# A change to a kernel

A Trainium2 kernel in raw Bass. Each change is traced through the code before it is run; then its result is given, and at the end why.

## The inputs

From the reference program:

~~~python
D_MODEL = 1024
BATCH = 1
SEQ = 512
DEPTH = 1
D_PLE = 256
RWKV_WIDTH = D_MODEL // 2
RWKV_HEAD = 64
RWKV_HEADS = RWKV_WIDTH // RWKV_HEAD
DECAY_LORA = 64
AAA_LORA = 64
GATE_LORA = 128
GN_EPS = RWKV_HEAD * 1e-5
DIFF_WIDTH = D_MODEL // 2
DIFF_HEADS = 4
DIFF_HEAD_DIM = DIFF_WIDTH // DIFF_HEADS // 2
SUBLN_EPS = 1e-5
Q_BLOCK = 128
D_FF = 4 * D_MODEL
NORM_EPS = 1e-6
RWKV_COLS = 3 * RWKV_WIDTH + DECAY_LORA + AAA_LORA + GATE_LORA
ATTN_COLS = 3 * DIFF_WIDTH
GATE_COLS = 2 * D_MODEL
IN_COLS = RWKV_COLS + ATTN_COLS + GATE_COLS
PLE_DIM = 256
EPS = 1e-6
GLA_HEADS = 4
GLA_DK = D_MODEL // 2 // GLA_HEADS
GLA_DV = D_MODEL // GLA_HEADS
GLA_RANK = 16
GLA_TAU = 16.0
GLA_CHUNK = 64
GLA_QK_W = GLA_HEADS * GLA_DK
GLA_V_W = GLA_HEADS * GLA_DV
ATT_GROUPS = ((128, 1), (512, 4), (2048, 16))
ATT_HEADS_PER_GROUP = 4
ATT_HEAD_DIM = 128
N_ATT_GROUPS = len(ATT_GROUPS)
N_ATT_HEADS = N_ATT_GROUPS * ATT_HEADS_PER_GROUP
ATT_W = ATT_HEADS_PER_GROUP * ATT_HEAD_DIM
def setup_inputs(seed=0):
    out = dict(first_inputs(seed))
    for name, value in second_inputs(seed + 1).items():
        if name != "x":
            out[name + "_2"] = value
    return out
def setup_inputs(seed=0):
    import zlib
    import numpy as np
    out = dict(_drawn_inputs(seed))
    spreads = {}
    factors = {'rwkv_w2': 8.0,
     'rwkv_a0': 3.804,
     'rwkv_a2': 4.272,
     'rwkv_k_k': 6.357,
     'rwkv_k_a': 3.326,
     'rwkv_lnx_w': 3.485,
     'rwkv_lnx_b': 8.0,
     'lam_k1': 2.745,
     'lam_k2': 4.305,
     'norm_ple_g': 7.851,
     'ln1_2': 4.016,
     'b_a_2': 3.345,
     'gla_gn_2': 22.068,
     'ln2_2': 12.078,
     'ln3_2': 200.0,
     'ln_f_2': 22.675,
     'p_2': 8.0,
     'w_pp_2': 8.0,
     'w_pg_2': 8.0,
     'rel_bias_2': 6.071}
    for name, (base, spread) in spreads.items():
        noise = np.random.default_rng([zlib.crc32(name.encode()), seed]).standard_normal(out[name].shape)
        drawn = base * np.exp(spread * noise) if base else spread * noise
        out[name] = jnp.asarray(drawn.astype(out[name].dtype))
    for name, factor in factors.items():
        out[name] = (out[name] * factor).astype(out[name].dtype)
    return out
~~~

## The kernel

This version passes the check below. Parts that the changes do not touch are left out, as marked.

~~~python
from contextlib import ExitStack
import numpy as np
import concourse.bass as bass
from concourse import mybir
ACT = mybir.ActivationFunctionType
ALU = mybir.AluOpType
AXX = mybir.AxisListType.X
F32 = mybir.dt.float32
F32R = mybir.dt.float32r
U32 = mybir.dt.uint32
S = 512
D = 1024
# ... lines 13 to 21 left out
P_CONST, P_SMALL, P_SCAN, P_LNW, P_ACC, P_SQ, P_RST, P_RST2, P_T = 0, 1, 2, 3, 4, 5, 6, 7, 8
# ... lines 23 to 33 left out
def constants():
# ... lines 35 to 46 left out
    c = dict(c_ident=np.eye(128), c_masks=np.stack([strict, incl]), c_causal=t[:, None] <= t[None, :], c_alibi=alibi, c_rel=rel)
# ... lines 48 to 62 left out
class Noted:
    def __init__(self, notes):
        self.notes = notes
    def then_inc(self, sem, n):
        self.notes.append(("inc", sem.name, n))
class Stream:
# ... lines 69 to 71 left out
    def wait_ge(self, *events):
        for sem, value in events:
            if self.e is None:
                self.notes.append(("wait", sem, value))
            elif value and self.met.get(sem.name, 0) < value:
                self.met[sem.name] = value
                self.e.wait_ge(sem, value)
    def put(self, ns, call, table=None):
        if self.e is None:
            self.notes.append(("op", ns, table))
            return Noted(self.notes)
        return call(self.e)
    def dma_start(self, out, in_):
        if self.e is None:
            self.notes.append(("dma", self.dma_ns, 4 * int(np.prod(in_.shape))))
            return Noted(self.notes)
        return self.e.dma_start(out, in_)
# ... lines 89 to 108 left out
class Vector(Stream):
# ... lines 110 to 130 left out
    def add_max(self, out, a, b, top):
        return self.put(self.ns(a), lambda e: e.tensor_tensor_reduce(out, a, b, 1.0, NEG, ALU.add, ALU.max, top))
# ... lines 133 to 136 left out
class Pool(Vector):
    base, rate, last = 100, 1 / 3.5, None
    def mark(self, s, *keys):
        up = s.up(*keys)
# ... lines 141 to 144 left out
    def dma_add(self, out, in_):
        if self.e is None:
            self.notes.append(("dma", self.dma_ns, 8 * int(np.prod(in_.shape))))
# ... lines 148 to 154 left out
    def up(self, *keys):
        self.n += 1
        self.k.note(keys, self.sem, self.n)
        return self.sem, 1
    def up16(self, *keys):
        self.n += 16
        self.k.note(keys, self.sem, self.n)
        return self.sem, 16
# ... lines 163 to 168 left out
class Kernel:
# ... lines 170 to 173 left out
        self.pe, self.dv, self.ac = Tensor(196, 60), Vector(140, 60), Scalar(142, 450)
        self.pl, self.sp = Pool(60, 1040), Stream(60, 450)
# ... lines 176 to 179 left out
        self.chunks, self.units, self.need, self.need_lo, self.bank, self.bank_after = [], [], {}, {}, {}, {}
# ... lines 181 to 188 left out
    def sig(self, name):
        if name not in self.sigs:
            self.sigs[name] = Sig(self, self.ctx.enter_context(self.nc.semaphore("s_" + name)))
        return self.sigs[name]
# ... lines 193 to 196 left out
    def at(self, *key):
        if self.rehearsing:
            return key, None
        return self.ev[key]
    def page(self, name, page, shape, dtype=F32, off=0):
        self.names += 1
        return self.nc.alloc_sbuf_tensor_at(f"{name}_{self.names}", shape, dtype, offset=BASE + PAGE * page + off)
    def m(self, name, page, shape, dtype=F32, off=0):
        return self.page(name, P_M + page, shape, dtype, off)
    def small(self, name, *shape):
        n = -(-int(np.prod(shape)) // 8) * 8
        page = 0 if self.smalls[0] + n <= 512 else 1
        t = self.page(name, (P_SMALL, P_END)[page], [128] + list(shape), F32, 4 * self.smalls[page])
        self.smalls[page] += n
        assert self.smalls[page] <= (512, 472)[page]
# ... lines 212 to 222 left out
    def fixed_tiles(self):
        self.ident = self.page("ident", P_CONST, [128, 128])
        self.mask2 = self.page("mask2", P_CONST, [128, 2, 128], off=512)
        self.strict, self.incl = self.mask2[:, 0, :], self.mask2[:, 1, :]
        self.causal = self.page("causal", P_CONST, [128, 128], off=512)
        self.ones = self.page("ones", P_CONST, [128, 128], off=1536)
        self.pvt = self.small("pvt", 112)
        self.scan = self.page("scan", P_SCAN, [128, 512])
        self.lnw = self.page("lnw", P_LNW, [128, 512])
        self.T = [self.page("T", P_T + i, [128, 512]) for i in range(3)]
        self.SQ, self.ACC2 = self.page("SQ", P_SQ, [128, 512]), self.page("ACC2", P_SQ, [128, 512])
        self.ACC = self.page("ACC", P_ACC, [128, 512])
        self.RST, self.RST2 = self.page("RST", P_RST, [128, 512]), self.page("RST2", P_RST2, [128, 512])
        self.SQ2 = self.page("SQ2", P_RST2, [128, 512])
        self.AH, self.AL = self.page("AH", P_SQ, [128, 512], F32R), self.page("AL", P_RST, [128, 512], F32R)
        self.XH, self.XL = self.page("XH", P_XH, [128, 8, 512], F32R), self.page("XL", P_XL, [128, 8, 512], F32R)
        self.XT = self.page("XT", P_XT, [128, 8, 512])
        self.raw = [self.page("raw", P_RAW + 4 * i, [128, 2048]) for i in range(NRAW)]
        self.wh = [self.page("wh", P_WH + 2 * i, [128, 1024], F32R) for i in range(NW)]
        self.wl = [self.page("wl", P_WL + 2 * i, [128, 1024], F32R) for i in range(NW)]
# ... lines 243 to 247 left out
    def chunk(self, w, k0, nk, c0, ncol):
        ci = len(self.chunks)
        raw = self.raw[ci % NRAW][:, 0:nk * ncol].rearrange("p (k n) -> p k n", k=nk)
        self.chunks.append(dict(w=w, k0=k0, nk=nk, c0=c0, ncol=ncol, raw=raw))
        return ci
    def unit(self, src, kk, nn, ready, ci=None, rows=False):
# ... lines 254 to 259 left out
        self.units.append(dict(i=ui, src=src, hi=hi, lo=lo, both=both, kk=kk, nn=nn, ready=ready))
# ... lines 261 to 276 left out
        sp = self.sp
# ... lines 278 to 288 left out
        ac = self.ac
# ... lines 290 to 299 left out
        dv = self.dv
# ... lines 301 to 312 left out
        self.bank[key] = self.ps[b]
# ... lines 314 to 320 left out
        pe, bank = self.pe, self.bank[key]
# ... lines 322 to 337 left out
        pe, bank = self.pe, self.bank[key]
# ... lines 339 to 408 left out
    def pe_dense(self, s):
# ... lines 410 to 419 left out
        self.ring, self.last_use[2] = (0, 1), [("mx", 3, 3, 1)]
# ... lines 421 to 600 left out
        sp, a = self.sp, self.a
# ... lines 602 to 620 left out
        sp, a = self.sp, self.a
# ... lines 622 to 630 left out
    def pe_begin(self, s):
# ... lines 632 to 648 left out
        yield from self.pe_spread(s, "rst0", self.T[2], self.ps[5], ("begin", 5))
# ... lines 650 to 653 left out
    def dv_begin(self, s):
        dv = self.dv
# ... lines 656 to 679 left out
        yield from self.dv_spread(s, "rst0", self.rs, self.T[2])
# ... lines 681 to 702 left out
    def ac_begin(self, s):
        ac, a = self.ac, self.a
# ... lines 705 to 713 left out
        yield from self.ac_spread(s, "rst0", self.RST, self.ps[5])
# ... lines 715 to 717 left out
    def pl_begin(self, s):
# ... lines 719 to 721 left out
        pl.power(self.rs[:, :], self.ms[:, :], self.mhalf[:, 0:4]).then_inc(*pl.mark(s, ("rs", "rst0")))
    def ac_x(self, s):
        ac = self.ac
# ... lines 725 to 729 left out
        dv = self.dv
# ... lines 731 to 742 left out
        ac = self.ac
# ... lines 744 to 747 left out
    def pl_keep(self, s):
        pl = self.pl
        for f in range(8):
            yield
            pl.wait_ge(self.at("begin", f), *([self.at("chunk", 2)] if f else []))
            pl.dma_start(self.scr_x[f], self.XT[:, f, :]).then_inc(*self.sig(f"spill{f}").up16(("scrx", f)))
    def dv_spread(self, s, name, vec, dg):
        dv = self.dv
# ... lines 756 to 761 left out
        pe.wait_ge(self.at("dg", name), self.at(*free))
        for j in range(4):
            i = pe.transpose(bank[:, 128 * j:128 * j + 128], dg[:, 128 * j:128 * j + 128], self.ident[:, :])
        i.then_inc(*s.up(("spT", name)))
    def ac_spread(self, s, name, out, bank, *free):
        ac = self.ac
        yield
        ac.wait_ge(self.at("spT", name), *[self.at(*f) for f in free])
        ac.copy(out[:, :], bank[:, :]).then_inc(*s.up((name,)))
    SEQ = [("rw", 0), ("rw", 1), ("av", 0), ("aqk", 0), ("ga", 0), ("ga", 1), ("aqk", 1), ("ga", 2), ("ga", 3)]
    RW = [12, 13, 0, 1, 4, 5, 8, 9, 2, 3, 6, 7, 10, 11]
    def block1_tiles(self):
        m, page, small, scratch = self.m, self.page, self.small, self.scratch
        self.AR = [m("AR", 2 * i, [128, 2, 512]) for i in range(4)]
        self.BT = [m("BT", 8 + i, [128, 512]) for i in range(4)]
        self.KT = [m("KT", 12 + i, [128, 512]) for i in range(4)]
        self.V = [m("V", 16 + i, [128, 512]) for i in range(4)]
        self.GD, self.WA = m("GD", 20, [128, 512]), m("WA", 25, [128, 512])
        self.ND, self.NO = m("ND", 21, [128, 32, 32]), m("NO", 23, [128, 32, 32])
        self.UC = m("UC", 21, [128, 32, 32])
        self.LW, self.G2 = page("LW", P_SQ, [128, 512]), page("G2", P_RST2, [128, 512])
        self.BON, self.WC = small("BON", 4, 4, 2), small("WC", 4, 8)
        self.kn, self.rn = small("kn", 2, 8), small("rn", 2, 8)
        self.LS = [m("LS", 42 + i, [128, 512], F32R) for i in range(2)]
        self.LD = [m("LD", 44 + i, [128, 512], F32R) for i in range(2)]
        self.LL = m("LL", 46, [128, 512], F32R)
        self.prep_pages = [[m("prep_pages", 26 + 5 * p + x, [128, 512]) for x in range(5)] for p in range(2)]
        self.prep_dg = [self.T[2], self.SQ]
        self.rw_dst = {12: self.WA[:, :], 13: self.GD[:, :]}
        for i in range(4):
            self.rw_dst.update({i: self.AR[i][:, 1, :], 4 + i: self.KT[i][:, :], 8 + i: self.V[i][:, :]})
        self.scr_n, self.scr_u = scratch("scr_n", (32, 4, 32, 32)), scratch("scr_u", (32, 4, 32, 32))
        self.IN, self.IU, self.IW = m("IN", 26, [128, 32, 32]), m("IU", 28, [128, 32, 32]), m("IW", 30, [128, 512])
        self.OAH = [m("OAH", 2 * i, [128, 512], F32R) for i in range(4)]
        self.OAL = [m("OAL", 8 + i, [128, 512], F32R) for i in range(4)]
        self.x["OA"] = [t[:, :] for t in self.OAH], [t[:, :] for t in self.OAL]
        self.W = []
        for p0, out in ((25, self.T[2]), (36, self.SQ)):
            pg = lambda name, n, shape: m(name, p0 + n, shape)
            b = dict(ARB=pg("ARB", 0, [128, 2, 2, 128]), AKR=pg("AKR", 1, [128, 2, 2, 2, 64]), BP=pg("BP", 2, [128, 2, 2, 128]), KP=pg("KP", 3, [128, 2, 2, 128]),
                     VT=pg("VT", 4, [128, 2, 128]), MP=m("MP", p0 + 4, [128, 4, 64], off=1024), X=pg("X", 5, [128, 4, 128]), G=pg("G", 6, [128, 4, 128]),
                     UA=pg("UA", 7, [128, 4, 128]), UB=pg("UB", 8, [128, 2, 2, 128]), NB=pg("NB", 9, [128, 2, 2, 128]), SB=pg("SB", 10, [128, 4, 128]), out=out)
            b["st"] = [small("gst", 4) for _ in range(3)]
            self.W.append(b)
        self.W[0].update(banks=(self.ps[4], self.ps[5]), todo=WORK[0], may=[("inv",), ("su",), ("bonc", 2), ("bonc", 3)])
        self.W[1].update(banks=(self.ps[6], self.ps[7]), todo=WORK[1], may=[("tot", 3, 3), ("l", "OB", 3)])
        self.AV = m("AV", 36, [128, 4, 512])
        self.AQ = [m("AQ", 40 + 2 * i, [128, 2, 512]) for i in range(2)]
        self.AP = [m("AP", 44 + i, [128, 512]) for i in range(4)]
# ... lines 811 to 817 stand in the diff
        self.items = [(h, b) for h in range(4) for b in range(4)]
        self.scr_ga, self.scr_mb = scratch("scr_ga", (8, 128, 512)), scratch("scr_mb", (8, 128, 512))
        self.GA, self.MB = m("GA", 28, [128, 8, 512]), m("MB", 36, [128, 8, 512])
        self.MH, self.ML = m("MH", 12, [128, 8, 512], F32R), m("ML", 20, [128, 8, 512], F32R)
        self.x["MG"] = [self.MH[:, k, :] for k in range(8)], [self.ML[:, k, :] for k in range(8)]
    def tile_uses(self):
        T, use = self.T, self.use
        c = 0
        for what, pr in self.SEQ:
            if what == "rw":
                for n in (self.RW[0:8], self.RW[8:])[pr]:
                    use(("rw", n), T[c % 2], ("col", n))
                    c += 1
            if what == "ga":
                for n in (2 * pr, 2 * pr + 1):
                    use(("ga", n), T[c % 2], ("gad", n))
                    c += 1
        self.last_use[self.AP[3].name], self.last_use[self.scan.name] = [("tot", 3, 3)], [("fb", 3), ("bonc", 2), ("bonc", 3)]
        for n in range(8):
            use(("gb", n), (T[0], T[1], self.AP[3], self.scan)[n % 4], ("mbd", n))
        self.last_use[T[2].name] = [("l", "OA", i) for i in range(4)]
        for n in range(1, 8):
            use(("wo", 0, n), T[n % 2], ("sqa", 0, n))
        self.mlp_uses(0)
        for n in range(8):
            use(("pg", n), T[n % 2], ("xp", n))
        for n in range(1, 8):
            use(("psq", n), T[2], ("sqp", n))
        for n in range(1, 8):
            use(("psq2", n), self.SQ2, ("sqp2", n))
        use(("spB",), T[2], ("spT", "rstB"))
        use(("spC",), T[2], ("spT", "rst2B"))
        for h in range(4):
            for hf in range(2):
                use(("gn", h, hf), T[(2 * h + hf) % 3], ("gfb", h, hf))
        for n in range(8):
            use(("hr", n), T[n % 3], ("l", "OG", n))
        c = 0
        for pr in range(4):
            for n in (2 * pr, 2 * pr + 1):
                use(("gg", n), T[c % 3], ("mb2d", n))
                c += 1
        for pr in range(4):
            for n in (2 * pr, 2 * pr + 1):
                use(("gt", n), T[c % 3], ("mgs", n))
                c += 1
        for n in range(1, 8):
            use(("wo", 1, n), T[n % 2], ("sqa", 1, n))
        self.mlp_uses(1)
# ... lines 867 to 880 left out
    def dv_out1(self, s):
        dv = self.dv
        for what, pr in self.SEQ:
            if what == "rw":
                for n in (self.RW[0:8], self.RW[8:])[pr]:
                    yield
                    dv.wait_ge(self.at("acc", "rw", n), self.at("rst0"), *self.freed("rw", n))
# ... lines 888 to 891 left out
            elif what == "aqk":
                for c in range(2):
                    for i in range(2):
                        h = 2 * pr + i
                        yield
                        dv.wait_ge(self.at("acc", "aqk", c, h), self.at("rst0"), self.at("za", 3))
# ... lines 898 to 928 left out
    def dv_gate(self, s, name, n):
        dv = self.dv
        yield
        rst = {"ga": "rst0", "gb": "rst0", "pg": "rst1", "gg": "rstB", "gt": "rstB", "hr": "rstB"}[name]
# ... lines 933 to 935 left out
        ac, g = self.ac, self.tile[name, n]
# ... lines 937 to 939 left out
    def ac_out1(self, s):
        ac = self.ac
        for what, pr in self.SEQ:
# ... lines 943 to 953 left out
            elif what == "av":
                for j in range(4):
                    yield
                    ac.wait_ge(self.at("acc", "av", j), self.at("rs", "rst0"), self.at("lam"))
# ... lines 958 to 972 left out
        dv = self.dv
# ... lines 974 to 995 left out
    def ac_lora(self, s):
        ac = self.ac
# ... lines 998 to 1010 left out
        ac.wait_ge(self.at("col", 13), *[self.at("scrx", f) for f in range(8)])
        ac.activation(self.GD[:, :], self.GD[:, :], ACT.Sigmoid).then_inc(*s.up(("gd",)))
    def dv_lora(self, s):
        dv = self.dv
# ... lines 1015 to 1023 left out
    def pe_prep(self, s, i):
        self.patient = PATIENCE[2]
        pe, bank = self.pe, self.ps[4 + i % 2]
        pb, cs = self.prep_pages[i % 2][1], slice(128 * i, 128 * i + 128)
        for x, (name, free) in enumerate((("zw", ("abe", i - 2, 1) if i >= 2 else ("pv",) if i == 0 else ("rst0",)), ("za", ("sg", i)))):
# ... lines 1029 to 1058 left out
        ac, bank = self.ac, self.ps[4 + i % 2]
# ... lines 1060 to 1090 left out
    def dv_prep(self, s, i):
        dv, bank, p = self.dv, self.ps[4 + i % 2], i % 2
# ... lines 1093 to 1105 left out
        dv.wait_ge(self.at("rn", i), self.at("ll"), self.at("spT", "rst0"))
# ... lines 1107 to 1149 left out
        sp = self.sp
# ... lines 1151 to 1162 left out
    def dv_inverse(self, s):
        dv, N, U, W = self.dv, self.IN, self.IU, self.IW
# ... lines 1165 to 1168 left out
        for st in range(31):
            yield
            j, n = st + 1, 31 - st
            w = W[:, 0:j * n].rearrange("p (j t) -> p j t", t=n)
            dv.wait_ge(s.now(), self.at("nin"))
            dv.tensor_tensor(w, bc(U[:, 0:j, st], 2, n), bc(N[:, st, st + 1:32], 1, j), ALU.mult).then_inc(*s.up())
            yield
            dv.wait_ge(s.now())
            dv.tensor_tensor(U[:, 0:j, st + 1:32], U[:, 0:j, st + 1:32], w, ALU.add).then_inc(*s.up(("inv",)))
    def halves_of(self, w):
        return [(i, hf) for i in self.W[w]["todo"] for hf in range(2)]
    def pe_worker(self, s, w):
        self.patient = 0
        pe, b, at = self.pe, self.W[w], self.at
# ... lines 1183 to 1185 left out
        for i, hf in self.halves_of(w):
# ... lines 1187 to 1190 left out
            for h, bank in enumerate((B0, B1)):
# ... lines 1192 to 1194 left out
                if last is None:
                    pe.wait_ge(*([at("abe", 2, 1), at("abe", 3, 1)] if w == 0 else [at("l", "OB", 3), at("mx", 3, 3, 1)]))
# ... lines 1197 to 1302 left out
        bank, yc = self.W[w]["banks"][1], self.W[w]["out"]
# ... lines 1304 to 1309 left out
        pl, b, at = self.pl, self.W[w], self.at
# ... lines 1311 to 1333 left out
        ac, b, at = self.ac, self.W[w], self.at
# ... lines 1335 to 1373 left out
    def dv_worker(self, s, w):
        dv, b, at = self.dv, self.W[w], self.at
# ... lines 1376 to 1379 left out
        for i, hf in self.halves_of(w):
# ... lines 1381 to 1409 left out
            else:
                dv.wait_ge(*([at("kb", 2), at("spT", "rst0")] if w == 0 else [at("kb", 3)]))
# ... lines 1412 to 1418 left out
    def dv_group_norm(self, s, w):
        dv, b, at = self.dv, self.W[w], self.at
        out, (st_s, st_v, st_r), bank = b["out"], b["st"], b["banks"][1]
# ... lines 1422 to 1441 left out
            dv.tensor_scalar(st_v[:, :], st_v[:, :], 1.0 / 64, ALU.mult, GN_EPS, ALU.add).then_inc(*s.up(("gms", *me)))
            yield
            dv.wait_ge(at("gr", *me))
            dv.tensor_tensor(heads(yc), heads(yc), bc(st_r[:, :], 2, 64), ALU.mult).then_inc(*s.up())
            yield
            dv.wait_ge(s.now(), at("lnw"))
            dv.tensor_tensor(pairs(yc), pairs(yc), bc(self.lnw[:, 128 * i:128 * i + 128], 1, 2), ALU.mult).then_inc(*s.up())
            yield
            dv.wait_ge(s.now())
            dv.tensor_tensor(yc, yc, bv, ALU.add).then_inc(*s.up(("yf", *me)))
            yield
            dv.wait_ge(at("yab", *me))
            dv.tensor_tensor(bv, bv, bank[:, 256:512], ALU.mult).then_inc(*s.up(("ya", *me)))
            yield
            dv.wait_ge(at("oah", *me))
            dv.tensor_tensor(self.OAL[i][:, hc], bv, self.OAH[i][:, hc].bitcast(F32), ALU.subtract).then_inc(*s.up(("gdone", *me), ("l", "OA", i)))
    def ac_group_norm(self, s, w):
        ac, b, at = self.ac, self.W[w], self.at
        bank, out = b["banks"][1], b["out"]
        yc, bv = out[:, 0:256], out[:, 256:512]
        for i, hf in self.halves_of(w):
            me = (i, hf)
            yield
            ac.wait_ge(at("gyc", *me))
            ac.activation(bank[:, 256:512], yc, ACT.Square).then_inc(*s.up(("gsq", *me)))
            yield
            ac.wait_ge(at("yt", *me))
            ac.activation(bv, bank[:, 0:256], ACT.Identity, bias=self.vec("rwkv_lnx_b", i)).then_inc(*s.up(("yab", *me)))
            yield
            ac.wait_ge(at("ya", *me))
            ac.copy(self.OAH[i][:, 256 * hf:256 * hf + 256], bv).then_inc(*s.up(("oah", *me), ("h", "OA", i)))
    def pl_group_norm(self, s, w):
        pl, st = self.pl, self.W[w]["st"]
        for i, hf in self.halves_of(w):
            yield
            pl.wait_ge(*pl.idle(), self.at("gms", i, hf))
            pl.power(st[2][:, :], st[1][:, :], self.mhalf[:, 0:4]).then_inc(*pl.mark(s, ("gr", i, hf)))
    SCORES_FROM = ("free", "av", 0)
    def attn_pages(self, h, b):
        first = 6 * h + (0, 1, 2, 4)[b]
        return [first, first + 1] if b >= 2 else [first]
    def attn_parts(self, h, b):
        n = 128 * (b + 1)
        pg = [self.AP[p % 4] for p in self.attn_pages(h, b)]
        return [pg[0][:, 0:n], pg[1][:, 0:n] if b >= 2 else pg[0][:, n:2 * n]]
    def page_end(self, p):
        h, q = p // 6, p % 6
        return ("pt", h, (0, 1, 2, 2, 3, 3)[q]) if q in (0, 1, 2, 4) else ("cmb", h, (2, 3)[q == 5])
    def sp_attn(self, s):
# ... lines 1491 to 1498 stand in the diff
        last = [("begin", 6), self.SCORES_FROM]
        for h, b in self.items:
            n = 128 * (b + 1)
            yield
            qk = self.AQ[h % 2]
            pe.wait_ge(self.at("free", "aqk", 1, h), self.at("free", "aqk", 0, h), *[self.at(*e) for e in last])
            for c in range(2):
                rows, bank = slice(64 * c, 64 * c + 64), self.ps[(6, 2)[c]]
                pe.matmul(bank[:, 0:n], qk[rows, 0, 128 * b:128 * b + 128], qk[rows, 1, 0:n], True, True).then_inc(*s.up(("sc", h, b, c)))
            last = [("mx", h, b, 0), ("mx", h, b, 1)]
    def dv_scores(self, s):
        dv = self.dv
        for x, (h, b) in enumerate(self.items):
            n, st, P = 128 * (b + 1), self.st[x % 4], self.attn_parts(h, b)
            for c in range(2):
                bank = self.ps[(6, 2)[c]]
                yield
# ... lines 1516 to 1522 stand in the diff
        ac = self.ac
        for x, (h, b) in enumerate(self.items):
            st, P = self.st[x % 4], self.attn_parts(h, b)
            for c in range(2):
                yield
                ac.wait_ge(self.at("nm", h, b, c))
                ac.activation(P[c], P[c], ACT.Exp, bias=st[:, 2 + c:3 + c], accum=st[:, 4 + c:5 + c]).then_inc(*s.up(("e", h, b)))
    def dv_sums(self, s):
        dv = self.dv
        for x, (h, b) in enumerate(self.items):
            st, P = self.st[x % 4], self.attn_parts(h, b)
            yield
            dv.wait_ge(self.at("e", h, b), self.at("lam"))
            dv.reciprocal(st[:, 6:8], st[:, 4:6]).then_inc(*s.up())
            dv.wait_ge(s.now())
            dv.tensor_scalar(st[:, 7:8], st[:, 7:8], self.nlam[:, :], ALU.mult).then_inc(*s.up())
            dv.wait_ge(s.now())
            dv.tensor_scalar(P[1], P[1], st[:, 7:8], ALU.mult).then_inc(*s.up())
            dv.wait_ge(s.now())
            dv.scalar_tensor_tensor(P[0], P[0], st[:, 6:7], P[1], ALU.mult, ALU.add).then_inc(*s.up(("cmb", h, b)))
    def pe_sums(self, s):
        pe, at, bank, ob = self.pe, self.at, self.ps[7], self.ps[3]
        self.patient = PATIENCE[0]
        free = [("begin", 7)]
        for x in range(17):
            if x < 16:
                h, b = self.items[x]
                P = self.attn_parts(h, b)[0]
                yield
                pe.wait_ge(at("cmb", h, b), *[at(*e) for e in free])
                for k in range(b + 1):
                    t = pe.transpose(bank[:, 128 * k:128 * k + 128], P[:, 128 * k:128 * k + 128], self.ident[:, :])
                t.then_inc(*s.up(("pt", h, b)))
                free = [("pte", h, b)]
            if x:
                h, b = self.items[x - 1]
                pt = self.PT[(x - 1) % 2]
                yield
                pe.wait_ge(at("pte", h, b), *[at("free", "av", j) for j in range(4)])
                if b == 0 and h:
                    pe.wait_ge(at("obn", h - 1))
                for k in range(b + 1):
                    t = pe.matmul(ob[:, 128 * b:128 * b + 128], pt[:, 128 * k:128 * k + 128], self.AV[:, k, 128 * h:128 * h + 128], k == 0 and b == 0, k == b)
                t.then_inc(*s.up(("tot", h, b)))
                if b == 0 and h:
                    yield from self.pe_attn_norm(s, h - 1, free)
                    free = [("l", "OB", h - 1)]
        yield from self.pe_attn_norm(s, 3, free)
    def pe_attn_norm(self, s, h, free):
        pe, bank = self.pe, self.ps[7]
        yield
        pe.wait_ge(self.at("obn", h), *[self.at(*e) for e in free])
        for b in range(4):
            t = pe.transpose(bank[:, 128 * b:128 * b + 128], self.scan[:, 128 * b:128 * b + 128], self.ident[:, :])
        t.then_inc(*s.up(("fb", h)))
    def ac_sums(self, s):
        ac, bank = self.ac, self.ps[7]
        for x, (h, b) in enumerate(self.items):
            n, pt = 128 * (b + 1), self.PT[x % 2]
            yield
            ac.wait_ge(self.at("pt", h, b), *([self.at("tot", *self.items[x - 2])] if x >= 2 else [self.at("scrx", f) for f in range(8)]))
            ac.copy(pt[:, 0:n], bank[:, 0:n]).then_inc(*s.up(("pte", h, b)))
    def ac_attn_norm(self, s):
        ac, sq, ob = self.ac, self.scan, self.ps[3]
        for h in range(4):
            yield
            ac.wait_ge(self.at("tot", h, 3), *([self.at("fb", h - 1)] if h else [self.at(x, i) for x in ("cs", "a") for i in range(4)]))
            ac.activation(sq[:, :], ob[:, :], ACT.Square).then_inc(*s.up(("asq", h)))
            yield
            ac.wait_ge(self.at("fb", h), self.at("lam"), *[self.at("scrx", f) for f in range(8)])
            if h == 3:
                ac.wait_ge(self.at("tot", 3, 3))
            ac.copy(self.OBH[:, h, :], self.ps[7][:, :], self.sg[:, :]).then_inc(*s.up(("h", "OB", h)))
    def dv_attn_norm(self, s):
        dv, sq, ob = self.dv, self.scan, self.ps[3]
        four = lambda t: t[:, :].rearrange("p (b d) -> p b d", b=4)
        for h in range(4):
            ms, rs = self.o4[h % 2]
            yield
            dv.wait_ge(self.at("asq", h))
            dv.row_sum(ms[:, :], four(sq)).then_inc(*s.up())
            yield
            dv.wait_ge(s.now())
            dv.tensor_scalar(ms[:, :], ms[:, :], 1.0 / 128, ALU.mult, 1e-5, ALU.add).then_inc(*s.up(("ams", h)))
            yield
            dv.wait_ge(self.at("ars", h))
            dv.tensor_tensor(four(sq), four(ob), bc(rs[:, :], 2, 128), ALU.mult).then_inc(*s.up(("obn", h)))
            yield
            dv.wait_ge(self.at("h", "OB", h))
            dv.scalar_tensor_tensor(self.OBL[:, h, :], self.ps[7][:, :], self.sg[:, :], self.OBH[:, h, :].bitcast(F32),
                                    ALU.mult, ALU.subtract).then_inc(*s.up(("l", "OB", h)))
    def pl_attn_norm(self, s):
        pl = self.pl
        for h in range(4):
            ms, rs = self.o4[h % 2]
            yield
            pl.wait_ge(*pl.idle(), self.at("ams", h))
            pl.power(rs[:, :], ms[:, :], self.mhalf[:, 0:4]).then_inc(*pl.mark(s, ("ars", h)))
    def plan_block1(self):
        a, plan = self.a, self.plan
        w = a["w_in"][0]
        plan("rw", w, 0, 8, 1536, 256, "k", 2)
        for name, n in self.SEQ:
            if name == "rw":
                for c in (0, 512, 1024):
                    plan("rw", w, 0, 8, c + 256 * n, 256, "n", 2)
            elif name == "ga":
                plan("ga", w, 0, 8, 3328 + 256 * n, 256, "n", 2)
            elif name == "aqk":
                for c in (0, 512):
                    plan("aqk", w, 0, 8, 1792 + c + 256 * n, 256, "n", 2)
            else:
                for k0 in (0, 4):
                    plan("av", w, k0, 4, 1792 + 1024, 512, "k", 2)
        plan("gb", w, 0, 8, 4352, 256, "n", 2)
        for pr in range(4):
            if pr < 3:
                plan("gb", w, 0, 8, 4352 + 256 * (pr + 1), 256, "n", 2)
            plan("pb", a["w_proj_b"][0], 0, 4, 256 * pr, 256, "n", 1)
        for pr in range(2):
            plan("pa", a["w_proj_a"][0], 0, 4, 512 * pr, 512, "n", 2)
        for pr in range(4):
            plan("wo", a["w_out"][0], 0, 8, 256 * pr, 256, "n", 2)
        self.plan_ff(0, a["w_ff1"][0], a["w_ple"][0])
        for pr in range(4):
            plan("pg", a["w_ple_gate"][0], 0, 8, 256 * pr, 256, "n", 2)
    def plan_ff(self, blk, w1, wp):
# ... lines 1650 to 1652 left out
        def product(g, i):
            q, kind, k = made[i]
            us = [self.unit(self.RB[g][q][:, 2 * h:2 * h + 2, :], 2, 512, ("rb", blk, g, q) if kind == "rb" else ("ts", blk, g, k, h)) for h in range(2)]
            self.f2_units.setdefault((blk, g), []).append(us)
# ... lines 1657 to 1669 left out
        sp = self.sp
# ... lines 1671 to 1674 left out
    def sp_load1(self, s):
        sp = self.sp
# ... lines 1677 to 1682 left out
        for n in (0, 2, 4, 6):
            yield
            sp.wait_ge(self.at("scrx", n), self.at("scrx", n + 1), self.at("acc", "pb", 7))
# ... lines 1686 to 1694 left out
        dv = self.dv
# ... lines 1696 to 1700 left out
        ac = self.ac
# ... lines 1702 to 1706 left out
        dv = self.dv
# ... lines 1708 to 1717 left out
        ac = self.ac
# ... lines 1719 to 1726 left out
        dv = self.dv
# ... lines 1728 to 1734 left out
    def mlp_tiles(self):
# ... lines 1736 to 1743 left out
        self.E = self.page("E", P_SCAN, [128, 4, 256])
# ... lines 1745 to 1748 left out
        self.PPH = [self.page("PPH", p, [128, 512], F32R) for p in (P_SQ, P_RST)]
        self.PPL = [self.page("PPL", p, [128, 512], F32R) for p in (P_RST2, P_T + 2)]
        for n in ("PP0", "PP1"):
            self.x[n] = [t[:, :] for t in self.PPH], [t[:, :] for t in self.PPL]
        self.PLT = self.page("PLT", P_XL, [128, 8, 512])
        self.prows = self.page("prows", P_SCAN, [128, 4, 256])
# ... lines 1755 to 1776 left out
        ac = self.ac
# ... lines 1778 to 1785 left out
        dv, at = self.dv, self.at
# ... lines 1787 to 1819 left out
        pl, at = self.pl, self.at
# ... lines 1821 to 1830 left out
        sp, at = self.sp, self.at
# ... lines 1832 to 1841 left out
        dv = self.dv
# ... lines 1843 to 1857 left out
        ac = self.ac
# ... lines 1859 to 1870 left out
        ac = self.ac
# ... lines 1872 to 1895 left out
        dv = self.dv
# ... lines 1897 to 1906 left out
        ac = self.ac
# ... lines 1908 to 1916 left out
        dv = self.dv
# ... lines 1918 to 1927 left out
        ac = self.ac
# ... lines 1929 to 1935 left out
        ac = self.ac
# ... lines 1937 to 1942 left out
        dv = self.dv
# ... lines 1944 to 1957 left out
        ac = self.ac
# ... lines 1959 to 1963 left out
        dv = self.dv
# ... lines 1965 to 1984 left out
        ac = self.ac
# ... lines 1986 to 1998 left out
        dv = self.dv
# ... lines 2000 to 2029 left out
        dv = self.dv
# ... lines 2031 to 2094 left out
    def block2_tiles(self):
        m, page, small, scratch = self.m, self.page, self.small, self.scratch
# ... lines 2097 to 2102 left out
        self.BI = [page("BI", P_ACC, [128, 4, 256]), page("BI", P_LNW, [128, 4, 128]), page("BI", P_RST2, [128, 4, 128])]
# ... lines 2104 to 2108 left out
        self.GP = [[m("GP", 28 + i, [128, 512]) for i in range(3)], [m("GP", 35, [128, 512]), m("GP", 36, [128, 512]), page("GP", P_LNW, [128, 512])]]
# ... lines 2110 to 2116 left out
        self.P = [m("P", 41, [128, 4, 896]), m("P", 48, [128, 4, 512]), m("P", 52, [128, 4, 512])]
# ... lines 2118 to 2134 left out
        self.lnf = page("lnf", P_SCAN, [128, 1024])
# ... lines 2136 to 2200 left out
        dv = self.dv
# ... lines 2202 to 2219 left out
        for g, (w, after) in enumerate(((256, ("m2",)), (128, ("gq", 3)), (128, ("x2", 7)))):
# ... lines 2221 to 2226 left out
        sp = self.sp
# ... lines 2228 to 2250 left out
        ac = self.ac
# ... lines 2252 to 2256 left out
        dv = self.dv
# ... lines 2258 to 2261 left out
        dv, at = self.dv, self.at
        yield
        bank = self.bank[("ha",)]
# ... lines 2265 to 2309 left out
        ac, at = self.ac, self.at
# ... lines 2311 to 2333 left out
        dv, at = self.dv, self.at
# ... lines 2335 to 2345 left out
        ac, at = self.ac, self.at
# ... lines 2347 to 2355 left out
        dv, at = self.dv, self.at
# ... lines 2357 to 2365 left out
        sp = self.sp
# ... lines 2367 to 2391 left out
        ac, at = self.ac, self.at
# ... lines 2393 to 2413 left out
        dv, at = self.dv, self.at
# ... lines 2415 to 2438 left out
        pe, at, bank = self.pe, self.at, self.gla_bank
# ... lines 2440 to 2480 left out
        ac, at = self.ac, self.at
# ... lines 2482 to 2491 left out
        dv, at = self.dv, self.at
# ... lines 2493 to 2504 left out
    def ac_gla_norm(self, s):
        ac, at = self.ac, self.at
        for h in range(4):
            for hf in range(2):
                x, sq, ob = 2 * h + hf, self.tile["gn", h, hf], self.gla_bank["ob", h, hf]
                st = self.gst[x % 4]
# ... lines 2511 to 2514 left out
                for p in range(2):
                    ac.activation(sq[:, 256 * p:256 * p + 256], ob[:, 256 * p:256 * p + 256], ACT.Square, accum=st[:, p:p + 1]).then_inc(*s.up(("gsq2", h, hf)))
# ... lines 2517 to 2520 left out
        ac = self.ac
# ... lines 2522 to 2524 left out
    def dv_gla_norm(self, s):
        dv, at = self.dv, self.at
        for h in range(4):
            for hf in range(2):
                x, sq, ob = 2 * h + hf, self.tile["gn", h, hf], self.gla_bank["ob", h, hf]
                st = self.gst[x % 4]
                yield
                dv.wait_ge(at("gsq2", h, hf))
                dv.tensor_scalar(st[:, 0:2], st[:, 0:2], 1.0 / 256, ALU.mult, 1e-6, ALU.add).then_inc(*s.up(("gms2", h, hf)))
                yield
                dv.wait_ge(at("gr2", h, hf))
                dv.tensor_tensor(sq[:, :].rearrange("p (j d) -> p j d", j=2), ob[:, :].rearrange("p (j d) -> p j d", j=2),
                                 bc(st[:, 2:4], 2, 256), ALU.mult).then_inc(*s.up(("gob", h, hf)))
    def pl_gla_norm(self, s):
        pl = self.pl
        for h in range(4):
            for hf in range(2):
                st = self.gst[(2 * h + hf) % 4]
                yield
                pl.wait_ge(*pl.idle(), self.at("gms2", h, hf))
                pl.power(st[:, 2:4], st[:, 0:2], self.mhalf[:, 0:2]).then_inc(*pl.mark(s, ("gr2", h, hf)))
# ... lines 2546 to 2550 left out
        pe, at = self.pe, self.at
# ... lines 2552 to 2563 left out
    def dv_dil_scores(self, s):
        dv, at = self.dv, self.at
        for g in range(3):
            P, ST = self.P[g], self.ST[g]
            for h in range(4):
                x, o = 4 * g + h, 0
                for j, ((k0, n), (part, off)) in enumerate(zip(BLOCKS[g], self.dil_parts(g))):
# ... lines 2571 to 2573 left out
                    dv.add_max(P[:, h, o:o + n], bk[:, off:off + n], bi, ST[:, j, h, 0:1]).then_inc(*s.up(("dmx", g, h)))
# ... lines 2575 to 2581 left out
        st = [self.canon, self.ST[1], self.ST[2]]
        yield
        dv.wait_ge(at("canon"), at("dex", 2, 3), s.now())
        dv.tensor_tensor(M[:, :, :], st[0][:, :, :, 0], st[1][:, :, :, 0], ALU.max).then_inc(*s.up())
        dv.wait_ge(s.now())
        dv.tensor_tensor(M[:, :, :], M[:, :, :], st[2][:, :, :, 0], ALU.max).then_inc(*s.up())
        dv.wait_ge(s.now())
        for g in range(3):
            dv.tensor_tensor(E[:, g, :, :], st[g][:, :, :, 0], M[:, :, :], ALU.subtract).then_inc(*s.up(("dE",)))
        yield
        dv.wait_ge(at("dEx"))
        dv.tensor_tensor(dn[:, :, :], E[:, 0, :, :], st[0][:, :, :, 1], ALU.mult).then_inc(*s.up())
        for g in (1, 2):
            dv.wait_ge(s.now())
            dv.tensor_tensor(tm[:, :, :], E[:, g, :, :], st[g][:, :, :, 1], ALU.mult).then_inc(*s.up())
# ... lines 2597 to 2603 left out
    def ac_dil_scores(self, s):
        ac, at = self.ac, self.at
        for g in range(3):
            P, ST = self.P[g], self.ST[g]
            for h in range(4):
                o = 0
                for j, (k0, n) in enumerate(BLOCKS[g]):
                    yield
                    ac.wait_ge(at("dnm", g, h))
                    ac.activation(P[:, h, o:o + n], P[:, h, o:o + n], ACT.Exp, bias=self.NM[(4 * g + h) % 2][:, j:j + 1],
# ... lines 2614 to 2619 left out
        pl, at = self.pl, self.at
# ... lines 2621 to 2633 left out
    def dil_items(self, h):
        items = []
        for g in range(3):
            o = 0
            for j, (k0, n) in enumerate(BLOCKS[g]):
                for x in range(n // 128):
                    items.append((g, j, (k0 // 128 + x) if g == 0 else j, self.P[g][:, h, o + 128 * x:o + 128 * x + 128]))
                o += n
        return items
    def dv_dil_sum(self, s):
        dv, at = self.dv, self.at
        for h in range(4):
            for g in (1, 2, 0):
                o = 0
                for j, (k0, n) in enumerate(BLOCKS[g]):
                    yield
                    w = self.P[g][:, h, o:o + n]
# ... lines 2651 to 2657 left out
        pe, at = self.pe, self.at
# ... lines 2659 to 2677 left out
        ac, at = self.ac, self.at
# ... lines 2679 to 2700 left out
        ac = self.ac
# ... lines 2702 to 2714 left out
        ac = self.ac
# ... lines 2716 to 2722 left out
        dv, at = self.dv, self.at
# ... lines 2724 to 2735 left out
        ac = self.ac
# ... lines 2737 to 2742 left out
        ac = self.ac
# ... lines 2744 to 2749 left out
        dv, at = self.dv, self.at
# ... lines 2751 to 2768 left out
        ac = self.ac
# ... lines 2770 to 2783 left out
        sp = self.sp
# ... lines 2785 to 2833 left out
        yield "operands", None, self.ac_operands
    def pool_lanes(self):
        a = self.a
        yield "norms", 0, self.pl_norms
        yield "a", 0, lambda s: self.chain(self.pl_prep(s, 0), self.pl_prep(s, 2))
        yield "b", 0, lambda s: self.chain(self.pl_prep(s, 1), self.pl_prep(s, 3))
        yield "wa", 1000, lambda s: self.pl_worker(s, 0)
        yield "wb", 1000, lambda s: self.pl_worker(s, 1)
        yield "gna", 0, lambda s: self.pl_group_norm(s, 0)
        yield "gnb", 0, lambda s: self.pl_group_norm(s, 1)
        yield "onorm", 0, lambda s: self.chain(self.pl_attn_norm(s), self.pl_gla_norm(s), self.pl_last(s))
        yield "tsum", 0, self.pl_weight_sums
        yield "merge", 500, lambda s: self.chain(self.pl_merge(s), self.pl_blank2(s))
        yield "spill", 8000, lambda s: self.chain(self.pl_params(s), self.pl_keep(s), self.pl_ple(s, 0, a["p"][0, 0]), self.pl_rel_bias(s), self.pl_copy_bias(s), self.pl_spill2(s), self.pl_load_bias(s),
                                                  self.pl_dil(s), self.pl_ple(s, 1, a["p_2"][0, 0]), self.pl_lnf(s))
    def sync_lanes(self):
        yield "x", -10, self.sp_begin
        yield "params", 500, lambda s: self.chain(self.sp_params(s), self.sp_inverse(s))
        yield "attn", 0, lambda s: self.chain(self.sp_attn(s), self.sp_block2(s), self.sp_last(s))
        yield "spill", 1000, lambda s: self.chain(self.sp_spill1(s), self.sp_merge2(s))
        yield "load", 1000, self.sp_load1
        yield "w", 100, self.sp_w
        yield "second", 100, self.sp_second
    @staticmethod
    def chain(*parts):
        for part in parts:
            yield from part
            yield
    def rehearse(self):
        for eng, stream, lanes in (("pe", self.pe, self.tensor_lanes), ("dv", self.dv, self.vector_lanes), ("ac", self.ac, self.scalar_lanes),
                                   ("pl", self.pl, self.pool_lanes), ("sp", self.sp, self.sync_lanes)):
            self.order[eng] = []
            for name, slack, write in lanes():
                self.splitting = self.patient = self.late = 0
                lane = Lane(eng, name, write, slack)
                sig, gen = self.sig(f"{eng}_{name}"), None
                gen, more = write(sig), True
                while more:
                    stream.notes = []
                    try:
                        next(gen)
                    except StopIteration:
                        more = False
                    lane.steps.append(stream.notes)
                    lane.unit_of.append(self.splitting)
                    lane.patience.append(self.patient)
                    lane.late.append(self.late)
                self.lanes.append(lane)
        self.rehearsing = False
# ... lines 2883 to 2888 stand in the diff
        ready = {}
        def moment(sem, value):
            for v, t in when[sem]:
                if v >= value:
                    return t
        def can_go(lane):
            if lane in ready:
                return ready[lane]
            t, own = 0.0, {n[1] for n in lane.steps[lane.i] if n[0] == "inc"}
            for note in lane.steps[lane.i]:
                if note[0] == "wait":
                    sem, value = place[note[1]] if note[2] is None else (note[1].name, note[2])
                    if count.get(sem, 0) >= value:
                        t = max(t, moment(sem, value) if value else 0.0)
                    elif sem not in own:
                        return None
            ready[lane] = t = t + lane.late[lane.i]
            return t
        left = {eng: [l for l in self.lanes if l.stream == eng] for eng in streams}
        while any(left.values()):
            best = None
            for eng, lanes in left.items():
                go = [(can_go(l), l) for l in lanes]
                go = [x for x in go if x[0] is not None]
                if go:
                    start = max(clock[eng], min(t for t, _ in go))
                    if best is None or start < best[0]:
                        best = start, eng, [x for x in go if x[0] <= start]
            assert best is not None, "lanes wait for each other: " + str([(l.stream, l.name, l.i, l.steps[l.i][:6]) for ls in left.values() for l in ls])
            start, eng, go = best
            def due(x):
                t, l = x
                if eng == "pe":
                    return l.slack
                if l.slack is None:
                    need, lead = {("dv", "lo"): (self.need_lo, 2500), ("ac", "hi"): (self.need, 5000), ("ac", "operands"): (self.s_need, 5000),
                                  ("dv", "operands"): (self.s_need, 3500)}[eng, l.name]
                    return max(t, clock["pe"]) + 227 * (need[l.unit_of[l.i]] - dense) - lead
                return t + l.slack
            lane = min(go, key=due)[1]
            if eng == "pe":
                was = self.order[eng][-1] if self.order[eng] else lane
                dense_lane = [l for _, l in go if l.name == "dense"]
                if was.name == "dense" and dense_lane and all(start - t < l.patience[l.i] for t, l in go if l.name != "dense"):
                    lane = dense_lane[0]
            now, stream = start, streams[eng]
            if eng == "pe" and (lane.name == "dense") != (was.name == "dense"):
                now += 90
            for note in lane.steps[lane.i]:
                if note[0] == "wait":
                    sem, value = place[note[1]] if note[2] is None else (note[1].name, note[2])
                    if value:
                        now = max(now, moment(sem, value))
                elif note[0] == "op":
                    now += note[1]
                    end = now + stream.tail
                    if lane.name == "dense":
                        dense += 1
                    if note[2] in TABLES and table not in TABLES[note[2]]:
                        table = TABLES[note[2]][0]
                        now += 1300
                elif note[0] == "dma":
                    now += note[1]
                    end = dma_end[eng] = max(dma_end[eng], now + 1300) + note[2] / 290.0
                    end += 500
# ... lines 2954 to 2959 stand in the diff
            lane.i += 1
            if lane.i == len(lane.steps):
                left[eng].remove(lane)
        self.estimate = clock
    def write(self, eng, stream, e):
        stream.e, stream.met = e, {}
        self.pl.last = None
        for lane in self.order[eng]:
            if lane.gen is None:
                lane.gen = lane.write(self.sig(f"{eng}_{lane.name}"))
            next(lane.gen, None)
def build(nc, a, out):
    with ExitStack() as ctx:
        k = Kernel(nc, ctx, a, out)
        k.rehearse()
        k.arrange()
        with nc.Block() as block:
            @block.tensor
            def _(e):
                k.write("pe", k.pe, e)
            @block.vector
            def _(e):
                k.write("dv", k.dv, e)
            @block.scalar
            def _(e):
                k.write("ac", k.ac, e)
            @block.gpsimd
            def _(e):
                k.write("pl", k.pl, e)
            @block.sync
            def _(e):
                k.write("sp", k.sp, e)
_INS = [
    "x", "p", "norm_mix_g", "w_in", "rwkv_mu", "rwkv_w0", "rwkv_w2", "rwkv_a0", "rwkv_a2", "rwkv_g2", "rwkv_k_k", "rwkv_k_a", "rwkv_r_k", "rwkv_lnx_w", "rwkv_lnx_b", "lam_q1", "lam_k1", "lam_q2", "lam_k2", "diff_subln_g", "w_proj_a", "w_proj_b", "w_out", "norm_mlp_g", "w_ff1", "w_ff2", "norm_ple_g", "w_ple", "w_ple_gate", "final_norm_g", "p_2", "ln1_2", "w_in_2", "w_a2_2", "b_a_2", "gla_gn_2", "w_o_gla_2", "w_o_attn_2", "w_out_2", "ln2_2", "w_mlp1_2", "w_mlp2_2", "ln3_2", "w_pp_2", "w_pg_2", "rel_bias_2", "ln_f_2",
]
def kernel(**inputs):
    import numpy as _np
    import concourse.bacc as _bacc
    from concourse import mybir as _mybir
    from concourse.bass_utils import run_bass_kernel_spmd as _run
    nc = _bacc.Bacc("TRN2", target_bir_lowering=False, num_devices=1)
    arrays, aps = {}, {}
    given = {name: _np.ascontiguousarray(inputs[name]) for name in _INS}
    for name, a in {**given, **constants()}.items():
        arrays[f"in_{name}_dram"] = a
        aps[name] = nc.dram_tensor(f"in_{name}_dram", a.shape, _mybir.dt.from_np(a.dtype), kind="ExternalInput").ap()
    out = nc.dram_tensor("out_0_dram", (1, S, D), F32, kind="ExternalOutput").ap()
    build(nc, aps, out)
    r = _run(nc, [arrays], core_ids=[0])
    return r.results[0]["out_0_dram"]
~~~

## The check

Each version is built for the chip and then run in the instruction-level simulator with its race detector on. The run must end, and the outputs must be finite and agree with the reference within bounds. A version can fail by a data race, a semaphore race, a deadlock, NaN or inf, wrong values, a read of memory that it has not written, or a refusal by the build. The simulator fills memory that was never written with NaN and refuses most reads of bytes that still belong to an earlier tile.

## Change 1, to the kernel above

~~~diff
--- before.py
+++ after.py
@@ -811,7 +811,7 @@
         self.OBH, self.OBL = m("OBH", 48, [128, 4, 512], F32R), m("OBL", 52, [128, 4, 512], F32R)
         self.x["OB"] = [self.OBH[:, k, :] for k in range(4)], [self.OBL[:, k, :] for k in range(4)]
         self.PT = [m("PT", 51, [128, 512]), m("PT", 55, [128, 512])]
-        self.ALB = page("ALB", P_ACC, [128, 512])
+        self.ALB = [page("ALB", P_ACC, [128, 512]), m("ALB", 50, [128, 512])]
         self.st = [small("st", 8) for _ in range(4)]
         o4 = small("o4", 4, 4)
         self.o4 = [(o4[:, i, :], o4[:, 2 + i, :]) for i in range(2)]
@@ -1491,8 +1491,8 @@
         sp = self.sp
         for h in range(4):
             yield
-            sp.wait_ge(self.at("mx", h - 1, 3, 1) if h else self.at("rst0"))
-            sp.dma_start(self.ALB[:, :], self.a["c_alibi"][h]).then_inc(*self.sig("alb").up16(("alb", h)))
+            sp.wait_ge(*([self.at("mx", h - 2, 3, 1)] if h >= 2 else [self.at("rst0")] if h == 0 else [self.at("scrx", f) for f in range(8)]))
+            sp.dma_start(self.ALB[h % 2][:, :], self.a["c_alibi"][h]).then_inc(*self.sig(f"alb{h % 2}").up16(("alb", h)))
     def pe_scores(self, s):
         pe = self.pe
         self.patient = PATIENCE[0]
@@ -1516,7 +1516,7 @@
                 dv.wait_ge(self.at("sc", h, b, c), self.at("alb", h), *[self.at(*self.page_end(p - 4)) for p in self.attn_pages(h, b) if p >= 4])
                 if x >= 4:
                     dv.wait_ge(self.at("cmb", *self.items[x - 4]))
-                dv.add_max(P[c], bank[:, 0:n], self.ALB[:, 384 - 128 * b:512], st[:, c:c + 1]).then_inc(*s.up(("mx", h, b, c)))
+                dv.add_max(P[c], bank[:, 0:n], self.ALB[h % 2][:, 384 - 128 * b:512], st[:, c:c + 1]).then_inc(*s.up(("mx", h, b, c)))
                 dv.wait_ge(s.now())
                 dv.tensor_scalar(st[:, 2 + c:3 + c], st[:, c:c + 1], -1.0, ALU.mult).then_inc(*s.up(("nm", h, b, c)))
     def ac_scores(self, s):
@@ -2883,6 +2883,7 @@
         for sig in self.sigs.values():
             sig.n = 0
     def arrange(self):
+        self.tr = []
         streams = dict(pe=self.pe, dv=self.dv, ac=self.ac, pl=self.pl, sp=self.sp)
         when, count, clock, table, dma_end, dense = {}, {}, dict.fromkeys(streams, 0.0), "?", dict.fromkeys(streams, 0.0), 0
         place = {key: (sem.name, value) for key, (sem, value) in self.ev.items()}
@@ -2954,6 +2955,7 @@
                 else:
                     count[note[1]] = count.get(note[1], 0) + note[2]
                     when.setdefault(note[1], []).append((count[note[1]], end))
+            self.tr.append((eng, lane.name, lane.i, clock[eng], start, now))
             clock[eng] = now
             self.order[eng].append(lane)
             ready.pop(lane, None)
~~~

### Trace

1. Hunks in order.
   - `self.ALB` becomes two tiles: `P_ACC` as before, and a new `m("ALB", 50, [128, 512])`.
   - `sp_attn` loads head h into `ALB[h % 2]`, with new waits and semaphores `alb0` and `alb1`.
   - `dv_scores` reads `ALB[h % 2]`.
   - `arrange` gains `self.tr = []` and a tuple append.

2. Does the bookkeeping alter anything? The append reads `clock[eng]`, `start` and `now`, all set at that point. No instruction follows from it.

3. Sizes and legality. `[128, 512]` fp32 is 2048 bytes per partition, one page by the spacing of the neighbouring tiles. Page 50 lies inside an area already placed, so space does not grow. `add_max` still takes one PSUM input, one SBUF input and the same columns `384 - 128*b : 512`: width 128 for b=0, 512 for b=3.

4. Semaphores. `alb0` gets 16 from h=0 and 32 from h=2; `alb1` gets 16 from h=1 and 32 from h=3. The h=2 load waits for `("mx", 0, 3, 1)`, which follows the wait for `("alb", 0)`. The h=3 load waits for `("mx", 1, 3, 1)`, which follows `("alb", 1)`. No two DMAs are in flight on one semaphore, so a partial count cannot stand for another transfer. Two heads now load concurrently, but on different semaphores.

5. Reuse between loads. Page 50 is overwritten for h=3 only after the last read of h=1, since the DVE scores lane runs in order and each op carries its increment. `P_ACC` is treated likewise for h=2. The waited events are produced without any later load, so no cycle appears.

6. Who else owns page 50? `self.OBH = m("OBH", 48, [128, 4, 512])` covers pages 48, 49, 50 and 51. Page 50 is therefore exactly `OBH[:, 2, :]`. `PT[0]` on page 51 is `OBH[:, 3, :]`. The attention pages 44 to 47 and worker 1's pages 36 to 46 stay clear.

7. First use, h=1. The load waits for all eight `scrx` events, the guard the code also uses before writing `PT` and `OBH`. That covers the spill reads of `XT`, if `XT` lies here. The value of `P_XT` and the other readers of `XT` are in lines left out. OBH heads 0 and 1 use pages 48 and 49 and do not meet this tile.

8. Last use, h=3. Alibi for h=3 sits in page 50 until `("mx", 3, 3, 1)`. The other writer is `ac.copy(self.OBH[:, h, :], ...)` at h=2, which waits for `("fb", 2)`, `lam` and `scrx`. Does `fb 2` imply that the h=3 scores are finished?

9. `pe_sums` by hand, with items[11]=(2,3), items[12]=(3,0), items[13]=(3,1). At x=12 come `pt 3,0` and `tot 2,3`. At x=13 come `pt 3,1`, after `cmb 3,1`, then `tot 3,0`, then `pe_attn_norm(s, 2, free)` giving `fb 2`, which waits for `obn 2` and `pte 3,1`. So `fb 2` requires maxima up to item (3,1) only.

10. From the reader's side: `mx 3,3` uses pages 22 and 23, so it waits for `page_end(18)` = `pt 3,0` and `page_end(19)` = `pt 3,1`. It becomes possible just before `fb 2` does. It reads all 512 columns of page 50 twice, for c=0 and c=1. No printed wait makes the ACT copy follow it.

11. Could another wait close this? `if h == 3: ac.wait_ge(self.at("tot", 3, 3))` protects `PT[0]` in page 51, but only for h=3. Head 2 has no matching line. `obn 2` comes from DVE, so an accidental order exists if the arranged DVE stream puts `mx 3,3,1` before `obn 2`. That chain needs `asq 2`, a row sum, a Pool power and `obn 2` after `tot 2,3`, several microseconds, so the accident is conceivable. Dense work on PE or other DVE lanes can shift it, and the slacks in `vector_lanes` are left out.

12. Consequence. Unordered, ACT writes normalised attention output into page 50 while DVE reads alibi from it for item (3,3), perhaps (3,2) as well. The race detector sees a read and a write by two engines with no semaphore path. The architecture page of the Trainium skill says engines run in parallel and order themselves only through semaphores.

13. Weighing. Loads, semaphores and widths close. The fault met first is the pair of h=3 alibi reads and the `OBH[:, 2, :]` write, unguarded by any printed wait and saved only by a lucky static order. A data race is the forecast, with some weight left for that luck.

Verdict before the run: it fails with a data race (chance of passing: 30 in 100).

### Result

The version read memory that it had not written, or went out of bounds.

~~~text
RuntimeError: Attempt to read data for sbuf tensor ALB_145_193 (id: 150) accessed memory that's potentially conflicting with
  - OBH_140_188 (line 203, 
~~~

## Trying a fix

Steps 6 to 12 found this: OBH_140_188 and ALB_145_193 are the names behind `OBH[:, 2, :]` and `ALB[1]`, both page 50. The refusal, whose text is cut, is the late head-3 read itself. The head-2 copy must wait for `("mx", 3, 3, 1)`.

~~~diff
--- before.py
+++ after.py
@@ -1591,4 +1591,6 @@
             yield
             ac.wait_ge(self.at("fb", h), self.at("lam"), *[self.at("scrx", f) for f in range(8)])
+            if h == 2:
+                ac.wait_ge(self.at("mx", 3, 3, 1))
             if h == 3:
                 ac.wait_ge(self.at("tot", 3, 3))
~~~

The copy into page 50 now follows every alibi read. `mx 3,3` needs `pt 3,0`, `pt 3,1`, `cmb 2,3` and score products, none of which needs `("h", "OB", 2)`, so no cycle appears. No space is added. What remains is a new static order, and the head-1 load, guarded only by `scrx`: other readers of `XT`, likely in left-out lines, could still meet page 50. Chance of passing: 80 in 100.

The patched version passed the check.

The run confirms that one event, `("mx", 3, 3, 1)`, before the head-2 copy closes the refusal, in the simulator and not on a chip. It cures the fault with no more order than the shared page needs. Given up is the overlap of that copy, and of the `pt 3,2` transposes behind `("l", "OB", 2)`, with the last head-3 maxima. A page outside `OBH` would also do, if nothing else uses it over the same interval. The `XT` remark guesses at left-out lines.

## Why change 1 failed

The deciding rule is in the code and the stated check: an overwrite of shared bytes must be ordered after their last read, which between two engines takes a semaphore event. Before the change the only alibi tile lay at `P_ACC`, apart from `OBH`, so the head-2 copy needed no such event. A chip could be harmed too: the Trainium skill's page "Trainium Architecture — The Big Picture" calls unsynced concurrent access to the same memory a real hazard.

The trace in hindsight. The mechanism was reached; the class was wrong. Steps 6, 8, 9 and 10 hold on recount.

Step 13 went wrong with "A data race is the forecast". It weighed only the race detector and assumed that it would speak first. The stated check also "refuses most reads of bytes that still belong to an earlier tile", and here two differently named tiles share a page. If the copy runs first, the later `add_max` read can be refused. The separate allocations and the late readers (3,2) and (3,3) were printed, so that outcome should have ranked at least beside a data race.

Step 11's "conceivable" accidental order did not protect the failing run. Step 10 omitted the wait on `("cmb", 2, 3)` from `x >= 4`; it changes nothing in the finding. The patched version passed with step 7's `scrx` guard for head 1 unchanged.

To carry over. When a second buffer is placed on pages of another tile, list the writer of each overlapped slice and check that it is ordered after the buffer's last reader, by its own wait or through a chain of others. If it is not, and the two are separately named tiles, weigh the checker's refusal of the late read as well as a race.
